# Scaled F16 hi/lo operands in place of F32R for the later token and feature projections, with weights restaged through DRAM

A Trainium2 kernel in Tile, reviewed for correctness before it was run.

## The reference

~~~python
import jax, jax.numpy as jnp
from jax import lax
import numpy as np
D_MODEL = 1024
BATCH = 1
SEQ = 2048
DEPTH = 1
GRID_W = 64
CTX_LEN = 256
D_MIX = D_MODEL
D_ATTN = D_MIX // 2
D_POOL = D_MIX - D_ATTN
MLA_HEADS = 4
QK_NOPE_DIM = 128
QK_ROPE_DIM = 64
QK_HEAD_DIM = QK_NOPE_DIM + QK_ROPE_DIM
V_HEAD_DIM = D_ATTN // MLA_HEADS
Q_LORA_RANK = 256
KV_LORA_RANK = 128
ROPE_AXIS_DIM = QK_ROPE_DIM // 2
ROPE_BASE = 10000.0
POOL_WINDOWS = (2, 4, 8, 16)
POOL_GROUPS = len(POOL_WINDOWS)
POOL_GROUP_DIM = D_POOL // POOL_GROUPS
Q_BLOCK = 128
NORM_EPS = 1e-6
OFF_CQ = 0
OFF_CKV = OFF_CQ + Q_LORA_RANK
OFF_KR = OFF_CKV + KV_LORA_RANK
OFF_GA = OFF_KR + QK_ROPE_DIM
OFF_PIN = OFF_GA + D_ATTN
OFF_GP = OFF_PIN + D_POOL
D_IN_PROJ = OFF_GP + D_POOL
kernel_name = "hymba_mla_pool_adaln_prefix"
def _rms(x, g):
    xf = x.astype(jnp.float32)
    y = xf * lax.rsqrt(jnp.mean(xf * xf, axis=-1, keepdims=True) + NORM_EPS)
    return (y * g.astype(jnp.float32)).astype(x.dtype)
def _rotate_half(x):
    x1, x2 = jnp.split(x, 2, axis=-1)
    return jnp.concatenate([-x2, x1], axis=-1)
def _axial_rope_tables(L):
    rows = L // GRID_W
    row = jnp.repeat(jnp.arange(rows, dtype=jnp.float32), GRID_W)
    col = jnp.tile(jnp.arange(GRID_W, dtype=jnp.float32), rows)
    n_freq = ROPE_AXIS_DIM // 2
    inv = ROPE_BASE ** (-jnp.arange(n_freq, dtype=jnp.float32) / n_freq)
    ang_r = row[:, None] * inv
    ang_c = col[:, None] * inv
    ang = jnp.concatenate([ang_r, ang_r, ang_c, ang_c], axis=-1)
    return jnp.cos(ang), jnp.sin(ang)
def _apply_axial_rope(x, cos, sin):
    xr, xc = jnp.split(x, 2, axis=-1)
    rot = jnp.concatenate([_rotate_half(xr), _rotate_half(xc)], axis=-1)
    c = cos[:, None, :]
    s = sin[:, None, :]
    return (x.astype(jnp.float32) * c + rot.astype(jnp.float32) * s).astype(x.dtype)
def _mla_qkv(u, q_lora_g, w_uq, kv_lora_g, w_ukv, q_norm_g, k_norm_g, rope):
    B, L = u.shape[0], u.shape[1]
    cq = u[..., OFF_CQ:OFF_CKV]
    ckv = u[..., OFF_CKV:OFF_KR]
    k_rope = u[..., OFF_KR:OFF_GA]
    q = (_rms(cq, q_lora_g) @ w_uq).reshape(B, L, MLA_HEADS, QK_HEAD_DIM)
    kv = (_rms(ckv, kv_lora_g) @ w_ukv).reshape(B, L, MLA_HEADS, QK_NOPE_DIM + V_HEAD_DIM)
    k_nope, v = kv[..., :QK_NOPE_DIM], kv[..., QK_NOPE_DIM:]
    k = jnp.concatenate(
        [k_nope, jnp.broadcast_to(k_rope[:, :, None, :], (B, L, MLA_HEADS, QK_ROPE_DIM))], axis=-1)
    q = _rms(q, q_norm_g)
    k = _rms(k, k_norm_g)
    if rope is not None:
        cos, sin = rope
        q = jnp.concatenate([q[..., :QK_NOPE_DIM], _apply_axial_rope(q[..., QK_NOPE_DIM:], cos, sin)], axis=-1)
        k = jnp.concatenate([k[..., :QK_NOPE_DIM], _apply_axial_rope(k[..., QK_NOPE_DIM:], cos, sin)], axis=-1)
    tr = lambda t: jnp.transpose(t, (0, 2, 1, 3))
    return tr(q), tr(k), tr(v)
def _attend(q, k, v):
    B, H, Lq, dk = q.shape
    nb = Lq // Q_BLOCK
    scale = QK_HEAD_DIM ** -0.5
    qb = jnp.transpose(q.reshape(B, H, nb, Q_BLOCK, dk), (2, 0, 1, 3, 4))
    def one(qblk):
        s = jnp.einsum('bhqd,bhkd->bhqk', qblk, k).astype(jnp.float32) * scale
        p = jax.nn.softmax(s, axis=-1)
        return jnp.einsum('bhqk,bhkd->bhqd', p.astype(v.dtype), v)
    o = lax.map(one, qb)
    o = jnp.transpose(o, (1, 3, 0, 2, 4)).reshape(B, Lq, H * v.shape[-1])
    return o
def _multiscale_pool(u, w_pool, pool_scale):
    B, L, _ = u.shape
    ug = u.reshape(B, L, POOL_GROUPS, POOL_GROUP_DIM)
    cs = jnp.concatenate(
        [jnp.zeros((B, 1, POOL_GROUPS, POOL_GROUP_DIM), jnp.float32),
         jnp.cumsum(ug.astype(jnp.float32), axis=1)], axis=1)
    t = jnp.arange(L, dtype=jnp.int32)[:, None]
    w = jnp.array(POOL_WINDOWS, dtype=jnp.int32)[None, :]
    lo = jnp.clip(t - w // 2, 0, L)
    hi = jnp.clip(t - w // 2 + w, 0, L)
    g = jnp.arange(POOL_GROUPS, dtype=jnp.int32)[None, :]
    win_sum = cs[:, hi, g, :] - cs[:, lo, g, :]
    cnt = (hi - lo).astype(jnp.float32)[None, :, :, None]
    pooled = (win_sum / cnt - ug.astype(jnp.float32)).astype(u.dtype)
    y = jnp.einsum('blgc,gcd->blgd', pooled, w_pool).reshape(B, L, D_POOL)
    return y * pool_scale
def _branches(u, mla_out, w_pool, pool_scale):
    gate_a = u[..., OFF_GA:OFF_PIN]
    pool_in = u[..., OFF_PIN:OFF_GP]
    gate_p = u[..., OFF_GP:D_IN_PROJ]
    br_a = jax.nn.silu(gate_a) * mla_out
    br_p = jax.nn.silu(gate_p) * _multiscale_pool(pool_in, w_pool, pool_scale)
    return jnp.concatenate([br_a, br_p], axis=-1)
def setup_inputs(seed: int = 0) -> dict:
    key = jax.random.key(seed)
    ks = jax.random.split(key, 20)
    f32 = jnp.float32
    nrm = lambda k, shape, s: jax.random.normal(k, shape, f32) * s
    return {
        "x": nrm(ks[0], (BATCH, SEQ, D_MODEL), 1.0),
        "c": nrm(ks[1], (BATCH, D_MODEL), 1.0),
        "ctx": nrm(ks[2], (BATCH, CTX_LEN, D_MODEL), 1.0),
        "c_ctx": nrm(ks[3], (D_MODEL,), 1.0),
        "w_mod": nrm(ks[4], (DEPTH, D_MODEL, 3 * D_MODEL), 0.5 * D_MODEL ** -0.5),
        "b_mod": nrm(ks[5], (DEPTH, 3 * D_MODEL), 0.02),
        "norm_g": 1.0 + nrm(ks[6], (DEPTH, D_MODEL), 0.1),
        "w_in": nrm(ks[7], (DEPTH, D_MODEL, D_IN_PROJ), D_MODEL ** -0.5),
        "q_lora_g": 1.0 + nrm(ks[8], (DEPTH, Q_LORA_RANK), 0.1),
        "w_uq": nrm(ks[9], (DEPTH, Q_LORA_RANK, MLA_HEADS * QK_HEAD_DIM), Q_LORA_RANK ** -0.5),
        "kv_lora_g": 1.0 + nrm(ks[10], (DEPTH, KV_LORA_RANK), 0.1),
        "w_ukv": nrm(ks[11], (DEPTH, KV_LORA_RANK, MLA_HEADS * (QK_NOPE_DIM + V_HEAD_DIM)), KV_LORA_RANK ** -0.5),
        "q_norm_g": 1.0 + nrm(ks[12], (DEPTH, QK_HEAD_DIM), 0.1),
        "k_norm_g": 1.0 + nrm(ks[13], (DEPTH, QK_HEAD_DIM), 0.1),
        "w_pool": nrm(ks[14], (DEPTH, POOL_GROUPS, POOL_GROUP_DIM, POOL_GROUP_DIM), POOL_GROUP_DIM ** -0.5),
        "pool_scale": 1.0 + nrm(ks[15], (DEPTH, D_POOL), 0.1),
        "w_out": nrm(ks[16], (DEPTH, D_MIX, D_MODEL), D_MIX ** -0.5),
    }
def reference(x, c, ctx, c_ctx, w_mod, b_mod, norm_g, w_in, q_lora_g, w_uq, kv_lora_g, w_ukv,
              q_norm_g, k_norm_g, w_pool, pool_scale, w_out):
    L = x.shape[1]
    rope = _axial_rope_tables(L)
    for l in range(DEPTH):
        mod = jax.nn.silu(c) @ w_mod[l] + b_mod[l]
        shift, scale, gate = jnp.split(mod, 3, axis=-1)
        mod_c = jax.nn.silu(c_ctx) @ w_mod[l] + b_mod[l]
        shift_c, scale_c, gate_c = jnp.split(mod_c, 3, axis=-1)
        h = _rms(x, norm_g[l]) * (1.0 + scale[:, None, :]) + shift[:, None, :]
        hc = _rms(ctx, norm_g[l]) * (1.0 + scale_c) + shift_c
        u = h @ w_in[l]
        uc = hc @ w_in[l]
        q, k, v = _mla_qkv(u, q_lora_g[l], w_uq[l], kv_lora_g[l], w_ukv[l],
                           q_norm_g[l], k_norm_g[l], rope)
        qc, kc, vc = _mla_qkv(uc, q_lora_g[l], w_uq[l], kv_lora_g[l], w_ukv[l],
                              q_norm_g[l], k_norm_g[l], None)
        k_all = jnp.concatenate([kc, k], axis=2)
        v_all = jnp.concatenate([vc, v], axis=2)
        attn = _attend(q, k_all, v_all)
        y = _branches(u, attn, w_pool[l], pool_scale[l]) @ w_out[l]
        x_new = x + gate[:, None, :] * y
        if l < DEPTH - 1:
            attn_c = _attend(qc, kc, vc)
            yc = _branches(uc, attn_c, w_pool[l], pool_scale[l]) @ w_out[l]
            ctx = ctx + gate_c * yc
        x = x_new
    return x
_drawn_inputs = setup_inputs
def setup_inputs(seed=0):
    import zlib
    import numpy as np
    out = dict(_drawn_inputs(seed))
    spreads = {}
    factors = {'ctx': 8.0,
     'c_ctx': 8.0,
     'b_mod': 5.518,
     'norm_g': 2.944,
     'q_lora_g': 8.0,
     'w_uq': 4.885,
     'kv_lora_g': 8.0,
     'q_norm_g': 8.0,
     'k_norm_g': 8.0,
     'pool_scale': 4.402}
    for name, (base, spread) in spreads.items():
        noise = np.random.default_rng([zlib.crc32(name.encode()), seed]).standard_normal(out[name].shape)
        drawn = base * np.exp(spread * noise) if base else spread * noise
        out[name] = __import__('jax').numpy.asarray(drawn.astype(out[name].dtype))
    for name, factor in factors.items():
        out[name] = (out[name] * factor).astype(out[name].dtype)
    return out
~~~

## The kernel before

This version passed the check below.

Parts that the change does not touch are left out, as marked.

~~~python
from contextlib import ExitStack
import concourse.bass as bass
import concourse.tile as tile
from concourse import mybir
from concourse.masks import make_identity
from concourse._compat import with_exitstack
F32 = mybir.dt.float32
F32R = mybir.dt.float32r
F16 = mybir.dt.float16
AF = mybir.ActivationFunctionType
ALU = mybir.AluOpType
AX = mybir.AxisListType
S, L, D = 2048, 256, 1024
KT = D // 128
H = 4
DN, DR, DV = 128, 64, 128
DQK = DN + DR
QR = 256
NTOK = 448
HB = 256
NKEY = L + S
NJ = NKEY // 128
EPS = 1e-6
SCALE = DQK ** -0.5
KW = 1536
QKG, VG, PG = 2.0 ** 11, 2.0 ** 12, 15.0
LN2 = 0.6931471805599453
BUFS = {"W": 5, "B": 8, "M": 6, "T": 10, "U": 5}
STARTUP = "X0 N0 L0 K0 X1 A0 N1 B0 L1 C0 A1 D0 L2 E0 B1 K1 L3 G0 A2 E1 G1 C1 D1 B2 C2 A3 B3 E2 K2 F0 G2 R0 C3 K3 D2 E3 R1 R2 D3 G3 R3"
KPS = (8, 4, 0, 3)
LO_POOL = ((1, 0), (1, 1))
WLO_POOL = (0, 3)
TOK_ORDER = [(hf, k) for hf in (0, 1, "c", 2, 3, 4, 5, 6, 7) for k in range(2)]
TOK_STEPS = (0, 1, 5, 9, 14, 18, 27, 29, 30, 42, 48, 52, 55, 58, 63, 69, 72, 76)
AT = (0, 0, 2, 4, 6)
X_AT = {0: "c", 11: 2}
PROD_AT = {"c": (3, 3), 2: (16, 1), 4: (35, 3), 6: (54, 1)}
GATE_AT = (25, 3)
KV_AT = 79
Q_AT = 87
ATT_AT = 88
ATT_N = 2
ATT_MAX = 18
LAG = 28
LAG_END, LAG_LAST = 28, 22
K_PF = (3, 5)
WO_AT = (1, 4, 7, 10, 13, 15, 17, 18)
BR_AT = 16
CHUNKS = ((0, 512), (512, 512), (1024, 512), (1536, 512), (2048, 256))
G_A, G_PIN, G_P = 448, 960, 1472
@with_exitstack
def tile_hybrid_block(ctx: ExitStack, tc: tile.TileContext, x, c, cx, c_ctx, w_mod, b_mod, norm_g,
                      w_in, q_lora_g, w_uq, kv_lora_g, w_ukv, q_norm_g, k_norm_g, w_pool,
                      pool_scale, w_out, rope_t, edge_t, out):
    nc = tc.nc
    x, cx, out = x[0], cx[0], out[0]
    w_mod, w_in, w_uq, w_ukv, w_pool, w_out = (w[0] for w in (w_mod, w_in, w_uq, w_ukv, w_pool, w_out))
    b_mod, norm_g, q_lora_g, kv_lora_g = b_mod[0], norm_g[0], q_lora_g[0], kv_lora_g[0]
    q_norm_g, k_norm_g, pool_scale, c = q_norm_g[0], k_norm_g[0], pool_scale[0], c[0]
    cst = ctx.enter_context(tc.tile_pool(name="cst", bufs=1))
    sb = ctx.enter_context(tc.tile_pool(name="sb", bufs=1))
    sm = ctx.enter_context(tc.tile_pool(name="sm", bufs=3))
    ps = ctx.enter_context(tc.tile_pool(name="ps", bufs=1, space=bass.MemoryType.PSUM))
    dr = ctx.enter_context(tc.tile_pool(name="dr", bufs=1, space=bass.MemoryType.DRAM))
    PBUFS = {"A": 5, "X": 2, "O": 1}
    uid = [0]
    def nm(s):
        uid[0] += 1
        return f"{s}{uid[0]}"
    def st(tag, shape, dt=F32):
        return sb.tile([128] + list(shape), dt, tag=tag, bufs=BUFS[tag], name=nm(tag))
    def pt(tag, shape=(512,), dt=F32):
        return ps.tile([128, *shape], dt, tag=tag, bufs=PBUFS[tag], name=nm("p" + tag))
    def small(n, tag):
        return sm.tile([128, n], F32, tag=tag, name=nm(tag))
    def split(src, hi, lo, eng=None):
        a = nc.scalar.activation(out=hi, in_=src, func=AF.Copy)
        (eng or nc.vector).tensor_tensor(out=lo, in0=src, in1=hi if hi.dtype == F16 else hi.bitcast(F32),
                                         op=ALU.subtract)
        return a.ins
    def rsqrt_mean(ssq, n, k, tag, gain=1.0):
        t = small(k, tag + "m")
        nc.vector.tensor_scalar(out=t, in0=ssq, scalar1=1.0 / (n * gain * gain), scalar2=EPS / (gain * gain),
                                op0=ALU.mult, op1=ALU.add)
        r = small(k, tag + "r")
        nc.gpsimd.tensor_tensor(out=r, in0=t, in1=nhalf[:, :k], op=ALU.pow)
        return r
    kd = dr.tile([H, 128, 3, NKEY], F16, name="kd")
    vd = dr.tile([128, NJ, 2, 128], F16, name="vd")
    qd = dr.tile([128, H * 4, 512, 2], F16, name="qd")
    qrd = dr.tile([128, 2 * 4, 512, 2], F16, name="qrd")
    gad = dr.tile([H, 128, S], F32, name="gad")
    brd = dr.tile([2, H, 128, S], F32, name="brd")
    gated = dr.tile([D], F32, name="gated")
    rvd = dr.tile([16, 512], F32, name="rvd")
    ident = cst.tile([128, 128], F32, name="ident")
    make_identity(nc, ident)
    ident16 = cst.tile([128, 128], F16, name="ident16")
    nc.vector.tensor_copy(out=ident16, in_=ident)
    nhalf = cst.tile([128, 8], F32, name="nhalf")
    nc.vector.memset(nhalf, -0.5)
    junk = cst.tile([128, D], mybir.dt.bfloat16, name="junk")
    ones = cst.tile([128, 1], F32, name="ones")
    nc.vector.memset(ones, 1.0)
    queue = []
    def order(a, b, why):
        tc.add_manual_dep(b, a.name, mybir.DependencyInfo(mybir.DependencyClass.NoSync, mybir.DependencyReason.DATA),
                          reason=why)
    def load(out, in_):
        d = nc.sync.dma_start(out=out, in_=in_)
        if queue:
            if queue[-1] is not None:
                order(queue[-1], d.ins, "order of the first loads")
            queue.append(d.ins)
    queue.append(None)
    def to_cols(vecs, name):
        rows = st("T", [128])
        n = 0
        for v in vecs:
            k = v.shape[0] // 128
            load(out=rows[n:n + k, :], in_=v.rearrange("(a b) -> a b", b=128))
            n += k
        p = pt("X")
        nc.tensor.transpose(p[:, :n], rows[0:n, :], ident[0:n, 0:n])
        col = cst.tile([128, n], F32, name=name)
        nc.vector.tensor_copy(out=col, in_=p[:, :n])
        return col
    ccol = to_cols((c, c_ctx), "ccol")
    sc = cst.tile([128, 16], F32, name="sc")
    nc.scalar.activation(out=sc, in_=ccol, func=AF.Silu)
    half_src = {"c": (cx, 0)}
    for i in range(8):
        half_src[i] = (x, i * HB)
    xt = {}
    def load_x(hf):
        src, t0 = half_src[hf]
        t = st("B", [2, D])
        xt[hf] = t
        for k in range(2):
            load(out=t[:, k], in_=src[t0 + k * 128:t0 + (k + 1) * 128, :])
            ssq = small(1, "xs")
            nc.scalar.activation(out=junk, in_=t[:, k], func=AF.Square, accum_out=ssq)
            r = rsqrt_mean(ssq, D, 1, "x")
            nc.vector.tensor_scalar(out=t[:, k], in0=t[:, k], scalar1=r, scalar2=None, op0=ALU.mult)
    FORDER = [(f, g) for g in range(H) for f in (G_PIN, G_P, G_A)]
    wq = []
    def load_w(n):
        f, g = FORDER[n % 12]
        raw = st("M", [KT, 128])
        load(out=raw, in_=w_in[:, f + g * 128:f + (g + 1) * 128].rearrange("(k p) n -> p k n", p=128))
        w = st("B", [2, KT, 128], F32R)
        split(raw, w[:, 0], w[:, 1])
        wq.append(w)
    wth = [st("B", [2304], F32R) for _ in range(2)]
    wtl = st("W", [4608], F32R)
    wtok = [[w[:, 0:1792].rearrange("p (k n) -> p k n", k=4) for w in wth],
            [wtl[:, i * 1792:(i + 1) * 1792].rearrange("p (k n) -> p k n", k=4) for i in range(2)]]
    uk = [wth[0][:, 1792:2304], wtl[:, 3584:4096]]
    def load_wtok(kk):
        raw = st("M", [2, NTOK])
        load(out=raw, in_=w_in[kk * 256:(kk + 1) * 256, 0:NTOK].rearrange("(k p) n -> p k n", p=128))
        k0 = kk % 2 * 2
        split(raw, wtok[0][kk // 2][:, k0:k0 + 2, :], wtok[1][kk // 2][:, k0:k0 + 2, :],
              nc.gpsimd if kk in WLO_POOL else None)
    scv = sc.rearrange("p (s k) -> p k s", k=KT)
    modc = cst.tile([128, 4, 4, 2], F32, name="modc")
    ac, shc = cst.tile([128, KT, 2], F32, name="ac"), cst.tile([128, KT, 2], F32, name="shc")
    accx = [st("M", [2, 512]) for _ in range(2)]
    hT = {}
    for hf in range(2):
        hw = st("W", [2, KT, HB], F32R)
        hT[hf] = (hw[:, 0], hw[:, 1])
    def produce(t, hf, k2):
        si = 1 if hf == "c" else 0
        hi, lo = hT[hf]
        p = pt("X")
        pv = p.rearrange("p (k n) -> p k n", k=2)
        for kk in range(2):
            for k in range(2):
                kt = k2 * 2 + kk
                nc.tensor.transpose(pv[:, kk, k * 128:(k + 1) * 128], t[:, k, kt * 128:(kt + 1) * 128], ident)
        h = st("T", [2, HB])
        for kk in range(2):
            kt = k2 * 2 + kk
            nc.scalar.activation(out=h[:, kk, :], in_=pv[:, kk, :], func=AF.Identity,
                                 scale=ac[:, kt, si:si + 1], bias=shc[:, kt, si:si + 1])
        split(h, hi[:, k2 * 2:k2 * 2 + 2, :], lo[:, k2 * 2:k2 * 2 + 2, :], nc.gpsimd if (hf, k2) in LO_POOL else None)
    def tok_mm(p, hf, k, kts):
        hi, lo = hT[hf]
        c0 = QR if hf == "c" else 0
        for kt in kts:
            wh, wl = (w[kt // 4][:, kt % 4, c0:NTOK] for w in wtok)
            for n, (a, b) in enumerate(((hi, wh), (hi, wl), (lo, wh))):
                nc.tensor.matmul(p[:, c0:NTOK], lhsT=a[:, kt, k * 128:(k + 1) * 128], rhs=b,
                                 start=(kt == 0 and n == 0), stop=(kt == KT - 1 and n == 2))
    tokp = {}
    wms, accs = {}, {}
    def mod_load(b):
        if b < 2:
            w = st("W", [KT, 2, 256])
            ch = [w[:, 2 * k2:2 * k2 + 2] for k2 in range(4)]
        else:
            ch = []
            for i in range(2):
                w = st("B", [4, 2, 256])
                ch += [w[:, 0:2], w[:, 2:4]]
        src = w_mod[:, 0:2 * D].rearrange("(k p) (s n) -> p k s n", p=128, s=2)[:, :, :, b * 256:(b + 1) * 256]
        for k2 in range(KT // 2):
            for s_ in range(2):
                load(out=ch[k2][:, :, s_], in_=src[:, 2 * k2:2 * k2 + 2, 1 - s_])
        wms[b] = [t.rearrange("p k s n -> p k (s n)") for t in ch]
    def mod_sums(b):
        wm, k0 = wms[b], KPS[b]
        accs[b] = st("T", [512])
        for k in range(k0, KT):
            o = accs[b]
            if k == k0:
                nc.vector.tensor_scalar(out=o, in0=wm[k // 2][:, k % 2, :], scalar1=scv[:, k, 0:1], scalar2=None, op0=ALU.mult)
            else:
                nc.vector.scalar_tensor_tensor(out=o, in0=wm[k // 2][:, k % 2, :], scalar=scv[:, k, 0:1], in1=o,
                                               op0=ALU.mult, op1=ALU.add)
            o = accx[b // 2][:, b % 2, :]
            t = o if k == k0 else st("T", [512])
            nc.scalar.activation(out=t, in_=wm[k // 2][:, k % 2, :], func=AF.Copy, scale=scv[:, k, 1:2])
            if k > k0:
                nc.gpsimd.tensor_tensor(out=o, in0=o, in1=t, op=ALU.add)
    def mod_cols(b, s, mcv):
        sl = slice(2 * b, 2 * b + 2)
        nc.vector.tensor_tensor(out=modc[:, b, :, s], in0=mcv, in1=modc[:, b, :, s], op=ALU.add)
        nc.vector.scalar_tensor_tensor(out=ac[:, sl, s], in0=modc[:, b, 0:2, s], scalar=1.0, in1=normc[:, sl],
                                       op0=ALU.add, op1=ALU.mult)
        nc.vector.tensor_copy(out=shc[:, sl, s], in_=modc[:, b, 2:4, s])
    def mod_sum(b):
        wm, k0 = wms[b], KPS[b]
        mc = pt("X")
        mcv = mc[:, 0:8].rearrange("p (k s) -> p k s", s=2)
        if k0:
            mp = pt("O")
            for k in range(k0):
                nc.tensor.matmul(mp[0:2, :], lhsT=scv[:, k, :], rhs=wm[k // 2][:, k % 2, :], start=(k == 0),
                                 stop=(k == k0 - 1))
            mrow = st("T", [512])
            nc.scalar.copy(out=mrow[0:2, :], in_=mp[0:2, :])
        for i in range(4):
            if k0:
                nc.tensor.matmul(mcv[:, i, :], lhsT=mrow[0:2, i * 128:(i + 1) * 128], rhs=ident[0:2, 0:2],
                                 start=True, stop=(k0 == KT))
            if k0 < KT:
# ... lines 249 to 286 left out
    def load_rest(n):
# ... lines 288 to 294 left out
        elif n < 3:
# ... lines 296 to 299 left out
            raw = raw[:, 0:H * DQK]
            load(out=raw, in_=w_uq[k * 128:(k + 1) * 128, :])
            nc.vector.tensor_scalar(out=raw, in0=raw, scalar1=qlc[:, k:k + 1], scalar2=None, op0=ALU.mult)
            split(raw, w[:, 0, k, :], w[:, 1, k, :])
        else:
            raw = raw[:, 0:512].rearrange("p (g d) -> p g d", g=H)
            load(out=raw, in_=w_pool.rearrange("g c d -> c g d"))
            split(raw, wph, wpl)
    act = {"L": mod_load, "X": load_x, "N": vec_cols, "K": load_wtok, "F": load_w, "R": load_rest,
           "A": lambda b: KPS[b] < KT and mod_sums(b), "B": mod_sum,
           "C": lambda b: produce(xt[0], 0, b), "E": lambda b: produce(xt[1], 1, b),
           "D": lambda b: first_tok(b, 0), "G": lambda b: first_tok(b, 1)}
# ... lines 312 to 315 left out
    edge = cst.tile([128, 4, 16], F32, name="edge")
    nc.sync.dma_start(out=edge, in_=edge_t.partition_broadcast(128))
    gr = cst.tile([128, 2, 2, DR], F32, name="gr")
# ... lines 319 to 329 left out
    nc.vector.tensor_copy(out=gpm[:, 0, DN:256].rearrange("p (a b) -> p a b", a=2), in_=gall[:, :, DN:])
    nc.vector.tensor_scalar(out=gpm[:, 1], in0=gpm[:, 0], scalar1=-1.0, scalar2=None, op0=ALU.mult)
    gmx = cst.tile([128, 2, 4], F32, name="gmx")
    nc.vector.tensor_reduce(out=gmx, in_=gpm.rearrange("p s (a b) -> p s a b", a=4), op=ALU.max, axis=AX.X)
    gm = cst.tile([128, 8], F32, name="gm")
    nc.vector.tensor_tensor(out=gm[:, 0:4], in0=gmx[:, 0], in1=gmx[:, 1], op=ALU.max)
    nc.vector.tensor_tensor(out=gm[:, 0:1], in0=gm[:, 0:1], in1=gm[:, 1:2], op=ALU.max)
    nc.vector.tensor_scalar(out=gm[:, 2:4], in0=gm[:, 2:4], scalar1=1e-18, scalar2=None, op0=ALU.max)
    nc.vector.tensor_tensor(out=gm[:, 4:5], in0=gm[:, 2:3], in1=gm[:, 3:4], op=ALU.mult)
    nc.vector.tensor_tensor(out=gm[:, 4:5], in0=gm[:, 4:5], in1=gm[:, 0:1], op=ALU.max)
    nc.vector.tensor_scalar(out=gm[:, 6:7], in0=gm[:, 4:5], scalar1=SCALE / QKG ** 2, scalar2=None, op0=ALU.mult)
    nc.vector.tensor_scalar(out=gm[:, 7:8], in0=gm[:, 4:5], scalar1=-SCALE / QKG ** 2, scalar2=None, op0=ALU.mult)
    nc.vector.reciprocal(out=gm[:, 4:5], in_=gm[:, 4:5])
    nc.vector.reciprocal(out=gm[:, 5:6], in_=gm[:, 2:3])
    nc.vector.tensor_tensor(out=gm[:, 3:4], in0=gm[:, 2:3], in1=gm[:, 4:5], op=ALU.mult)
    escale, nescale = gm[:, 6:7], gm[:, 7:8]
    gqk = cst.tile([128, 1], F32, name="gqk")
    nc.vector.tensor_scalar(out=gqk, in0=qkc[:, 0:1], scalar1=qkc[:, 1:2], scalar2=gm[:, 4:5], op0=ALU.mult, op1=ALU.mult)
    for i, f in ((0, gm[:, 5:6]), (1, gm[:, 3:4])):
        nc.vector.tensor_scalar(out=gr[:, i], in0=gr[:, i], scalar1=f, scalar2=None, op0=ALU.mult)
    def prod(hf):
        if hf not in xt:
            load_x(hf)
        t = xt.pop(hf)
        hw = st("W", [2, KT, HB], F32R)
        hT[hf] = (hw[:, 0], hw[:, 1])
        for k2 in range(KT // 2):
            produce(t, hf, k2)
            yield
    def tok(hf, k):
        is_c = hf == "c"
        c0 = QR if is_c else 0
        j = k if is_c else 2 + hf * 2 + k
        n16 = j - 2
        q0 = n16 // 8 * 256 + n16 % 2 * 128 + n16 % 8 // 2 * 32
        p = tokp.pop((hf, k), None)
        if p is None:
            p = pt("A")
            tok_mm(p, hf, k, range(KT))
        u = st("T", [NTOK])
        nc.scalar.copy(out=u[:, c0:NTOK], in_=p[:, c0:NTOK])
        yield
        if not is_c:
            cs = st("U", [2, DR])
            nc.sync.dma_start(out=cs, in_=rope_t[hf * 2 + k])
            tab = st("U", [4, DR])
            nc.gpsimd.tensor_tensor(out=tab.rearrange("p (a b) d -> p a b d", a=2), in0=gr,
                                    in1=cs.unsqueeze(1).broadcast_to([128, 2, 2, DR]), op=ALU.mult)
        ssq = small(3, "us")
        for i, (a, b) in enumerate(((0, 256), (256, 384), (384, 448))):
            if i or not is_c:
                nc.scalar.activation(out=junk[:, a:b], in_=u[:, a:b], func=AF.Square, accum_out=ssq[:, i:i + 1])
        rkv = rsqrt_mean(ssq[:, 1:2], 128, 1, "kv")
        nc.vector.tensor_scalar(out=u[:, 256:384], in0=u[:, 256:384], scalar1=rkv, scalar2=None, op0=ALU.mult)
        kr = sm.tile([128, DR], F32, tag="krp", bufs=2, name=nm("kr"))
        if is_c:
            nc.gpsimd.tensor_tensor(out=kr, in0=u[:, 384:448], in1=kg, op=ALU.mult)
        else:
            rq = rsqrt_mean(ssq[:, 0:1], QR, 1, "cq")
            nc.vector.tensor_scalar(out=u[:, 0:256], in0=u[:, 0:256], scalar1=rq, scalar2=None, op0=ALU.mult)
            kr2 = sm.tile([128, DR], F32, tag="krq", bufs=2, name=nm("kr2"))
            nc.gpsimd.tensor_tensor(out=kr, in0=u[:, 384:448], in1=tab[:, 2, :], op=ALU.mult)
            uv = u[:, 384:448].rearrange("p (a b c) -> p a b c", a=2, b=2)
            sv = tab[:, 3, :].rearrange("p (a b c) -> p a b c", a=2, b=2)
            kv2 = kr2.rearrange("p (a b c) -> p a b c", a=2, b=2)
            for b in range(2):
                nc.gpsimd.tensor_tensor(out=kv2[:, :, b, :], in0=uv[:, :, 1 - b, :], in1=sv[:, :, b, :], op=ALU.mult)
            nc.gpsimd.tensor_tensor(out=kr, in0=kr, in1=kr2, op=ALU.add)
        yield
        first = 2 if is_c else 0
        tp = pt("X")
        for i in range(first, 3):
            nc.tensor.transpose(tp[:, i * 128:(i + 1) * 128], u[:, i * 128:(i + 1) * 128], ident)
        lh, ll = st("T", [3, 128], F32R), st("T", [3, 128], F32R)
        tv = tp[:, 0:384].rearrange("p (i n) -> p i n", i=3)
        split(tv[:, first:], lh[:, first:], ll[:, first:])
        yield
        vp = st("T", [2, 128], F16)
        nc.scalar.activation(out=vp[:, 0], in_=u[:, 256:384], func=AF.Copy, scale=VG)
        nc.vector.scalar_tensor_tensor(out=vp[:, 1], in0=u[:, 256:384], scalar=VG, in1=vp[:, 0],
                                       op0=ALU.mult, op1=ALU.subtract)
        nc.sync.dma_start(out=vd[:, j], in_=vp)
        kp = pt("A")
        for n, (a, w) in enumerate(((lh, 0), (lh, 1), (ll, 0))):
            nc.tensor.matmul(kp, lhsT=a[:, 2, :], rhs=uk[w], start=(n == 0), stop=(n == 2))
        k4 = kp.rearrange("p (h n) -> p h n", h=H)
        sk = small(H, "sk")
        kn = st("T", [H, 128])
        krs = st("U", [H, DR])
        krp = st("U", [H, 2, DR], F16)
        for h in range(H):
            nc.scalar.activation(out=junk[:, 0:128], in_=k4[:, h], func=AF.Square, accum_out=sk[:, h:h + 1])
        nc.vector.tensor_scalar(out=sk, in0=sk, scalar1=ssq[:, 2:3], scalar2=None, op0=ALU.add)
        rk = rsqrt_mean(sk, DQK, H, "k", QKG)
        nc.vector.tensor_tensor(out=kn, in0=k4, in1=rk.unsqueeze(2).broadcast_to([128, H, 128]), op=ALU.mult)
# ... lines 425 to 428 left out
        if not is_c:
# ... lines 430 to 446 left out
            m2 = st("U", [H, DR])
            nc.gpsimd.tensor_tensor(out=m1, in0=qs[:, :, DN:], in1=tab[:, 0:1, :].broadcast_to([128, H, DR]),
                                    op=ALU.mult)
            for a in range(2):
                for b in range(2):
                    o = a * 32 + b * 16
                    s = DN + a * 32 + (1 - b) * 16
                    nc.gpsimd.tensor_tensor(out=m2[:, :, o:o + 16], in0=qs[:, :, s:s + 16],
                                            in1=tab[:, 1:2, o:o + 16].broadcast_to([128, H, 16]), op=ALU.mult)
            nc.gpsimd.tensor_tensor(out=m1, in0=m1, in1=m2, op=ALU.add)
        yield
        tp = pt("X")
        for h in range(H):
            nc.tensor.transpose(tp[:, h * 128:(h + 1) * 128], kn[:, h, :], ident)
        kh, kl = st("T", [H, 128], F16), st("T", [H, 128], F16)
        khf, klf = kh.rearrange("p h n -> p (h n)"), kl.rearrange("p h n -> p (h n)")
        nc.scalar.activation(out=khf, in_=tp, func=AF.Identity, scale=gqk)
        nc.vector.scalar_tensor_tensor(out=klf, in0=tp, scalar=gqk, in1=khf, op0=ALU.mult, op1=ALU.subtract)
        nc.sync.dma_start(out=kd[:, :, 0, ksl].rearrange("h p n -> p h n"), in_=kh)
        nc.sync.dma_start(out=kd[:, :, 1, ksl].rearrange("h p n -> p h n"), in_=kl)
        tk = pt("X", (H, 128), F16)
        for h in range(H):
            nc.tensor.transpose(tk[:, h], krp[:, h].rearrange("p c d -> p (c d)"), ident16)
        rk3 = st("U", [H, 128], F16)
        nc.vector.tensor_copy(out=rk3, in_=tk)
        nc.sync.dma_start(out=kd[:, :, 2, ksl].rearrange("h p n -> p h n"), in_=rk3)
        if is_c:
            return
        tp = pt("X")
        for h in range(H):
            nc.tensor.transpose(tp[:, h * 128:(h + 1) * 128], qs[:, h, 0:DN], ident)
        qo = st("T", [512, 2], F16)
        split(tp, qo[:, :, 0], qo[:, :, 1])
        nc.sync.dma_start(out=qd[:, :, q0:q0 + 32].rearrange("p b n c -> p b (n c)"),
                          in_=qo.rearrange("p (b n) c -> p b (n c)", n=32))
        tp = pt("X")
        for i in range(2):
            nc.tensor.transpose(tp[:, i * 128:(i + 1) * 128],
                                m1[:, 2 * i:2 * i + 2, :].rearrange("p h n -> p (h n)"), ident)
        qro = st("U", [256, 2], F16)
        split(tp[:, 0:256], qro[:, :, 0], qro[:, :, 1])
        nc.sync.dma_start(out=qrd[:, :, q0:q0 + 32].rearrange("p b n c -> p b (n c)"),
                          in_=qro.rearrange("p (b n) c -> p b (n c)", n=32))
    pinc = cst.tile([128, H, 16], F32, name="pinc")
    nc.vector.memset(pinc, 0.0)
    gpc = cst.tile([128, H, 8], F32, name="gpc")
    nc.vector.memset(gpc, 0.0)
    def feat_mm(n, halves, got):
        if n + 2 < 48:
            load_w(n + 2)
        w = wq.pop(0)
        p = pt("A")
        for i, hf in enumerate(halves):
            hi, lo = hT[hf]
            m = 0
            for kt in range(KT):
                for a, b in ((0, hi), (0, lo), (1, hi)):
                    nc.tensor.matmul(p[:, i * HB:(i + 1) * HB], lhsT=w[:, a, kt, :], rhs=b[:, kt, :],
                                     start=(m == 0), stop=(m == 23))
                    m += 1
            if i == 0:
                yield
        got.append(p)
    def feat(b):
        halves = (2 * b, 2 * b + 1)
        t0 = b * 512
        last = t0 + 512 == S
        o0 = max(t0 - 8, 0)
        o1 = S if last else t0 + 504
        a, e = o0 - t0 + 16, o1 - t0 + 16
        for g in range(H):
            got = []
            pin = st("T", [536])
            nc.gpsimd.tensor_copy(out=pin[:, 0:16], in_=pinc[:, g, :])
            yield from feat_mm(b * 12 + g * 3, halves, got)
            nc.scalar.copy(out=pin[:, 16:528], in_=got.pop())
            if last:
                nc.gpsimd.memset(pin[:, 528:536], 0.0)
            else:
                nc.gpsimd.tensor_copy(out=pinc[:, g, :], in_=pin[:, 512:528])
            rng = {g + 1: (a, e)}
            for m in range(g + 1, 1, -1):
                hh = 2 ** (m - 2)
                rng[m - 1] = (rng[m][0] - hh, rng[m][1] + hh)
            cur = pin
            for m in range(1, g + 2):
                lo_, hi_ = rng[m]
                nxt = st("T", [536])
                dl, dh = (1, 0) if m == 1 else (2 ** (m - 2), 2 ** (m - 2))
                nc.vector.tensor_tensor(out=nxt[:, lo_:hi_], in0=cur[:, lo_ - dl:hi_ - dl],
                                        in1=cur[:, lo_ + dh:hi_ + dh], op=ALU.add)
                cur = nxt
            if b == 0:
                nc.vector.tensor_tensor(out=cur[:, 16:24], in0=cur[:, 16:24], in1=edge[:, g, 0:8], op=ALU.mult)
            if last:
                nc.vector.tensor_tensor(out=cur[:, 520:528], in0=cur[:, 520:528], in1=edge[:, g, 8:16], op=ALU.mult)
            nc.vector.scalar_tensor_tensor(out=cur[:, a:e], in0=cur[:, a:e], scalar=1.0 / 2 ** (g + 1),
                                           in1=pin[:, a:e], op0=ALU.mult, op1=ALU.subtract)
            ph, pl = st("T", [536], F32R), st("T", [536], F32R)
            split(cur[:, a:e], ph[:, a:e], pl[:, a:e])
            yield
            gp = st("T", [520])
            nc.gpsimd.tensor_copy(out=gp[:, 0:8], in_=gpc[:, g, :])
            yield from feat_mm(b * 12 + g * 3 + 1, halves, got)
            nc.scalar.activation(out=gp[:, 8:520], in_=got.pop(), func=AF.Silu)
            if not last:
                nc.gpsimd.tensor_copy(out=gpc[:, g, :], in_=gp[:, 512:520])
            yield
            yield from feat_mm(b * 12 + g * 3 + 2, halves, got)
            ga = st("T", [512])
            nc.scalar.activation(out=ga, in_=got.pop(), func=AF.Silu)
            nc.sync.dma_start(out=gad[g, :, t0:t0 + 512], in_=ga)
            n0 = a
            while n0 < e:
                n1 = e if e - n0 <= 512 else n0 + 260
                pp = pt("O")
                for n, (w, r) in enumerate(((wph, ph), (wph, pl), (wpl, ph))):
                    nc.tensor.matmul(pp[:, 0:n1 - n0], lhsT=w[:, g, :], rhs=r[:, n0:n1],
                                     start=(n == 0), stop=(n == 2))
                bo = st("T", [512])
                nc.vector.scalar_tensor_tensor(out=bo[:, 0:n1 - n0], in0=pp[:, 0:n1 - n0], scalar=psc[:, g:g + 1],
                                               in1=gp[:, n0 - 8:n1 - 8], op0=ALU.mult, op1=ALU.mult)
                nc.sync.dma_start(out=brd[1, g, :, t0 + n0 - 16:t0 + n1 - 16], in_=bo[:, 0:n1 - n0])
                n0 = n1
            yield
    def gate_row():
        acc = st("M", [D])
        for k in range(KT):
            yield
            wr = st("M", [D])
            nc.sync.dma_start(out=wr, in_=w_mod[k * 128:(k + 1) * 128, 2 * D:3 * D])
            if k == 0:
                nc.vector.tensor_scalar(out=acc, in0=wr, scalar1=sc[:, 0:1], scalar2=None, op0=ALU.mult)
            else:
                nc.vector.scalar_tensor_tensor(out=acc, in0=wr, scalar=sc[:, k:k + 1], in1=acc,
                                               op0=ALU.mult, op1=ALU.add)
        yield
        g = st("M", [D])
        bm = st("M", [D])
        nc.sync.dma_start(out=bm[0:1, :], in_=b_mod[2 * D:3 * D].unsqueeze(0))
        for n in range(2):
            p = pt("X")
            nc.tensor.matmul(p[0:1, :], lhsT=ones, rhs=acc[:, n * 512:(n + 1) * 512], start=True, stop=True)
            nc.vector.tensor_tensor(out=g[0:1, n * 512:(n + 1) * 512], in0=p[0:1, :],
                                    in1=bm[0:1, n * 512:(n + 1) * 512], op=ALU.add)
        nc.sync.dma_start(out=gated.unsqueeze(0), in_=g[0:1, :])
    def run(*gens):
        for g in gens:
            for _ in g:
                pass
    plan = {}
    for key, s0 in zip(TOK_ORDER, TOK_STEPS):
        g = tok(*key)
        if key in tokp:
            next(g)
        for d in AT:
            plan.setdefault(s0 + d, []).insert(0, g)
    for hf, (s0, d) in PROD_AT.items():
        g = prod(hf)
        for i in range(4):
            plan.setdefault(s0 + d * i, []).append(g)
    g = ctx_cols()
    for i in range(5):
        plan.setdefault(i, []).append(g)
    g = gate_row()
    for i in range(10):
        plan.setdefault(GATE_AT[0] + GATE_AT[1] * i, []).append(g)
    K, V, qop = {}, [], {}
    def load_k(h, tiles=(0, 1)):
        for i in tiles:
            n = min(KW, NKEY - i * KW)
            t = st("B", [3, n], F16)
            nc.sync.dma_start(out=t, in_=kd[h, :, :, i * KW:i * KW + n])
            K.setdefault(h, []).append(t)
    wuv = []
    def load_v():
        t = st("B", [NJ, 2, 128], F16)
        nc.sync.dma_start(out=t, in_=vd)
        V.append(t)
        raw, w = st("T", [512]), st("M", [2, 512], F32R)
        nc.sync.dma_start(out=raw.rearrange("p (h n) -> p h n", h=H),
                          in_=w_ukv.rearrange("p (h t n) -> p t h n", h=H, t=2)[:, 1])
        nc.vector.tensor_scalar(out=raw, in0=raw, scalar1=kvlc, scalar2=1.0 / VG, op0=ALU.mult, op1=ALU.mult)
        split(raw, w[:, 0], w[:, 1])
        wuv.append(w)
    def load_q(blk):
        h, qb = blk
        t = st("M", [2, 512, 2], F16)
        r0 = (h % 2) * 64
        nc.sync.dma_start(out=t[:, 0], in_=qd[:, h * 4 + qb])
# ... lines 637 to 641 left out
    NP = 2 * len(blocks)
    TP, RS = {}, {}
    def flat(t):
        return t.rearrange("p a b c d -> p (a b c d)")
    def ksegs(c0, w):
        segs = []
        while w:
            i, o = divmod(c0, KW)
            n = min(w, KW - o)
            segs.append((i, o, n))
            c0, w = c0 + n, w - n
        return segs
    def scores(p, i):
        blk = blocks[p // 2]
        kt, q = K[blk[0]], qop[blk]
        if i == 0:
            if p < 2:
                tbuf.append(st("W", [4, 2, NJ, 32]))
            TP[p] = tbuf[p % 2]
        mx = small(8, "mx")
        sp = []
        for n, (c0, w) in enumerate(CHUNKS):
            b = pt("A" if n < 4 else "X")
            s0 = 0
            for ki, o, sn in ksegs(c0, w):
# ... lines 667 to 705 left out
    O = {}
# ... lines 707 to 755 left out
    def norm(n):
# ... lines 757 to 763 left out
        rr = sm.tile([4, 128], F32, tag="rr", bufs=2, name=nm("rr"))
# ... lines 765 to 773 left out
        return ga, rb
    def gate_norm(ga, rb):
        m = nc.gpsimd.tensor_tensor(out=ga.rearrange("p (r n) -> p r n", n=16),
                                    in0=ga.rearrange("p (r n) -> p r n", n=16),
# ... lines 778 to 797 left out
    def load_wo(a, b):
# ... lines 799 to 801 left out
        wraw[a, b] = raw
    def wo_pair(key, raw, tag):
        if tag == "W":
            w = st("W", [2, 4, 512], F32R)
# ... lines 806 to 853 left out
    PER = 10
    WO_PF = {26: (0, 0), 27: (0, 1), 28: (1, 0), 29: (1, 1)}
# ... lines 856 to 880 left out
    FORM = ((1, "A00", "B00"), (6, "S2", "T2"), (5, "S1", "T1"), (7, "S3", "T3"), (2, "A01", "B10"),
            (3, "S4", "B11"), (4, "A11", "T4"))
    pairs, op_last = [], []
    def load_pair(t2):
# ... lines 885 to 888 left out
        return br, xr
    def close(t2, xr, k, n, o, c0=0, c1=512, ops=(ALU.mult, ALU.add)):
        last = t2 == 7 and (k, n) == (1, 0)
        eng = nc.vector if last else nc.gpsimd
# ... lines 893 to 897 left out
        nc.sync.dma_start(out=out[r0:r0 + 128, n * 512 + c0:n * 512 + c1], in_=xr[:, k, n, c0:c1])
    def products(b, c, w, first, last_, c0=0, c1=512, kts=range(4)):
        for kt in kts:
            for m, (x0, x1) in enumerate(((0, 0), (0, 1), (1, 0))):
                nc.tensor.matmul(b[:, c0:c1], lhsT=c[:, x0, kt, :], rhs=w[x1][:, kt, c0:c1],
                                 start=(first and kt == kts[0] and m == 0), stop=(last_ and kt == kts[-1] and m == 2))
    def operand(src):
        c = st("M", [2, 4, 128], F32R)
        nc.scalar.activation(out=c[:, 0], in_=src, func=AF.Copy)
# ... lines 907 to 933 left out
    def out_pair(t2, v, xr, early={}):
        def add(b, a, c0=0, c1=512):
            o = st("T", [512])
            nc.vector.tensor_tensor(out=o[:, c0:c1], in0=b[:, c0:c1], in1=a[:, c0:c1], op=ALU.add)
# ... lines 938 to 1029 left out
_INS = ['x', 'c', 'ctx', 'c_ctx', 'w_mod', 'b_mod', 'norm_g', 'w_in', 'q_lora_g', 'w_uq', 'kv_lora_g',
        'w_ukv', 'q_norm_g', 'k_norm_g', 'w_pool', 'pool_scale', 'w_out']
_TABS = ('rope_t', 'edge_t')
def _shape_tables():
    import numpy as np
    row = np.repeat(np.arange(S // 64, dtype=np.float32), 64)
    colp = np.tile(np.arange(64, dtype=np.float32), S // 64)
# ... lines 1037 to 1050 left out
def kernel(**inputs):
# ... lines 1052 to 1060 left out
    for name, a in vals:
        arrays[f"in_{name}_dram"] = a
        args.append(nc.dram_tensor(f"in_{name}_dram", a.shape, _mybir.dt.from_np(a.dtype), kind="ExternalInput").ap())
    args.append(nc.dram_tensor("out_0_dram", (1, S, D), F32, kind="ExternalOutput").ap())
# ... lines 1065 to 1069 left out
~~~

## The change

The first two half-blocks keep their F32R hi/lo products, while the context rows and half-blocks 2 to 7 use F16 hi/lo pairs. Weights and modulated activations are multiplied by a factor of 2^15 over a norm bound, so that F16 cannot overflow, and the PSUM copies multiply by the inverse. Each feature weight is split to F16 once during the first feature block, stored in `wd`, and reloaded in the three later blocks. The token weights are reloaded and split into one resident F16 tile by a generator spread over the plan's steps, and `hT` moves from `W` slots to half-size `B` tiles.

~~~diff
--- before.py
+++ after.py
@@ -33,10 +33,11 @@
 TOK_ORDER = [(hf, k) for hf in (0, 1, "c", 2, 3, 4, 5, 6, 7) for k in range(2)]
 TOK_STEPS = (0, 1, 5, 9, 14, 18, 27, 29, 30, 42, 48, 52, 55, 58, 63, 69, 72, 76)
 AT = (0, 0, 2, 4, 6)
 X_AT = {0: "c", 11: 2}
-PROD_AT = {"c": (3, 3), 2: (16, 1), 4: (35, 3), 6: (54, 1)}
+PROD_AT = {"c": (6, 3), 2: (16, 1), 4: (35, 3), 6: (54, 1)}
 GATE_AT = (25, 3)
+TW_AT = (12, 2)
 KV_AT = 79
 Q_AT = 87
 ATT_AT = 88
 ATT_N = 2
@@ -92,8 +93,9 @@
     gad = dr.tile([H, 128, S], F32, name="gad")
     brd = dr.tile([2, H, 128, S], F32, name="brd")
     gated = dr.tile([D], F32, name="gated")
     rvd = dr.tile([16, 512], F32, name="rvd")
+    wd = dr.tile([12, 128, 2, KT, 128], F16, name="wd")
     ident = cst.tile([128, 128], F32, name="ident")
     make_identity(nc, ident)
     ident16 = cst.tile([128, 128], F16, name="ident16")
     nc.vector.tensor_copy(out=ident16, in_=ident)
@@ -101,8 +103,14 @@
     nc.vector.memset(nhalf, -0.5)
     junk = cst.tile([128, D], mybir.dt.bfloat16, name="junk")
     ones = cst.tile([128, 1], F32, name="ones")
     nc.vector.memset(ones, 1.0)
+    ones2 = cst.tile([128, 128], F32, name="ones2")
+    nc.vector.memset(ones2, 1.0)
+    ssw = cst.tile([128, 20], F32, name="ssw")
+    scl = cst.tile([128, 16], F32, name="scl")
+    unscl = cst.tile([128, 14], F32, name="unscl")
+    acs, shs = cst.tile([128, KT, 2], F32, name="acs"), cst.tile([128, KT, 2], F32, name="shs")
     queue = []
     def order(a, b, why):
         tc.add_manual_dep(b, a.name, mybir.DependencyInfo(mybir.DependencyClass.NoSync, mybir.DependencyReason.DATA),
                           reason=why)
@@ -143,15 +151,72 @@
             r = rsqrt_mean(ssq, D, 1, "x")
             nc.vector.tensor_scalar(out=t[:, k], in0=t[:, k], scalar1=r, scalar2=None, op0=ALU.mult)
     FORDER = [(f, g) for g in range(H) for f in (G_PIN, G_P, G_A)]
     wq = []
+    wraw16 = {}
     def load_w(n):
+        if n >= 12:
+            w = st("M", [2, KT, 128], F16)
+            load(out=w, in_=wd[n % 12])
+            wq.append(w)
+            return
         f, g = FORDER[n % 12]
         raw = st("M", [KT, 128])
         load(out=raw, in_=w_in[:, f + g * 128:f + (g + 1) * 128].rearrange("(k p) n -> p k n", p=128))
         w = st("B", [2, KT, 128], F32R)
         split(raw, w[:, 0], w[:, 1])
+        wraw16[n] = raw
         wq.append(w)
+    def scale_of(c, cols, bound=1.0):
+        p = pt("X")
+        nc.tensor.matmul(p[:, 0:cols.stop - cols.start], lhsT=ones2, rhs=ssw[:, cols], start=True, stop=True)
+        t = small(1, "sca")
+        nc.vector.reduce_sum(t, p[:, 0:cols.stop - cols.start], axis=AX.X)
+        nc.vector.tensor_scalar(out=t, in0=t, scalar1=bound * 2.0 ** -30, scalar2=1e-30, op0=ALU.mult, op1=ALU.add)
+        nc.gpsimd.tensor_tensor(out=scl[:, c:c + 1], in0=t, in1=nhalf[:, 0:1], op=ALU.pow)
+    def unscale(c, a, b):
+        nc.vector.tensor_tensor(out=unscl[:, c:c + 1], in0=scl[:, a:a + 1], in1=scl[:, b:b + 1], op=ALU.mult)
+        nc.vector.reciprocal(out=unscl[:, c:c + 1], in_=unscl[:, c:c + 1])
+    def split16(src, hi, lo, scale):
+        nc.scalar.activation(out=hi, in_=src, func=AF.Copy, scale=scale)
+        nc.vector.scalar_tensor_tensor(out=lo, in0=src, scalar=scale, in1=hi, op0=ALU.mult, op1=ALU.subtract)
+    def square(src, c, scale=1.0):
+        n = 1
+        for k in src.shape[1:]:
+            n *= k
+        o = junk[:, 0:n]
+        if len(src.shape) == 3:
+            o = o.rearrange("p (a b) -> p a b", a=src.shape[1])
+        nc.scalar.activation(out=o, in_=src, func=AF.Square, scale=scale, accum_out=ssw[:, c:c + 1])
+    def store_w16(n):
+        raw = wraw16.pop(n)
+        square(raw, n)
+        yield
+        scale_of(n, slice(n, n + 1))
+        unscale(n, n, 13)
+        w = st("M", [2, KT, 128], F16)
+        split16(raw, w[:, 0], w[:, 1], scl[:, n:n + 1])
+        nc.sync.dma_start(out=wd[n], in_=w)
+    def mod_scale(si):
+        for i, v in enumerate((ac, shc)):
+            square(v[:, :, si], 16 + 2 * si + i, (32.0, 1.0)[i])
+        scale_of(13 + si, slice(16 + 2 * si, 18 + 2 * si), 2.0)
+        for o, v in ((acs, ac), (shs, shc)):
+            nc.vector.tensor_scalar(out=o[:, :, si], in0=v[:, :, si], scalar1=scl[:, 13 + si:14 + si], scalar2=None,
+                                    op0=ALU.mult)
+    wt16 = []
+    def tok_weights():
+        scale_of(12, slice(12, 16))
+        for si in range(2):
+            unscale(12 + si, 12, 13 + si)
+        w = st("W", [2, KT, NTOK], F16)
+        wt16.append(w)
+        for kk in range(4):
+            yield
+            raw = st("M", [2, NTOK])
+            load(out=raw, in_=w_in[kk * 256:(kk + 1) * 256, 0:NTOK].rearrange("(k p) n -> p k n", p=128))
+            k = slice(2 * kk, 2 * kk + 2)
+            split16(raw, w[:, 0, k], w[:, 1, k], scl[:, 12:13])
     wth = [st("B", [2304], F32R) for _ in range(2)]
     wtl = st("W", [4608], F32R)
     wtok = [[w[:, 0:1792].rearrange("p (k n) -> p k n", k=4) for w in wth],
             [wtl[:, i * 1792:(i + 1) * 1792].rearrange("p (k n) -> p k n", k=4) for i in range(2)]]
@@ -161,8 +226,9 @@
         load(out=raw, in_=w_in[kk * 256:(kk + 1) * 256, 0:NTOK].rearrange("(k p) n -> p k n", p=128))
         k0 = kk % 2 * 2
         split(raw, wtok[0][kk // 2][:, k0:k0 + 2, :], wtok[1][kk // 2][:, k0:k0 + 2, :],
               nc.gpsimd if kk in WLO_POOL else None)
+        square(raw, 12 + kk)
     scv = sc.rearrange("p (s k) -> p k s", k=KT)
     modc = cst.tile([128, 4, 4, 2], F32, name="modc")
     ac, shc = cst.tile([128, KT, 2], F32, name="ac"), cst.tile([128, KT, 2], F32, name="shc")
     accx = [st("M", [2, 512]) for _ in range(2)]
@@ -181,16 +247,20 @@
                 nc.tensor.transpose(pv[:, kk, k * 128:(k + 1) * 128], t[:, k, kt * 128:(kt + 1) * 128], ident)
         h = st("T", [2, HB])
         for kk in range(2):
             kt = k2 * 2 + kk
+            g_, s_ = (acs, shs) if hi.dtype == F16 else (ac, shc)
             nc.scalar.activation(out=h[:, kk, :], in_=pv[:, kk, :], func=AF.Identity,
-                                 scale=ac[:, kt, si:si + 1], bias=shc[:, kt, si:si + 1])
+                                 scale=g_[:, kt, si:si + 1], bias=s_[:, kt, si:si + 1])
         split(h, hi[:, k2 * 2:k2 * 2 + 2, :], lo[:, k2 * 2:k2 * 2 + 2, :], nc.gpsimd if (hf, k2) in LO_POOL else None)
     def tok_mm(p, hf, k, kts):
         hi, lo = hT[hf]
         c0 = QR if hf == "c" else 0
         for kt in kts:
-            wh, wl = (w[kt // 4][:, kt % 4, c0:NTOK] for w in wtok)
+            if hi.dtype == F16:
+                wh, wl = (wt16[0][:, i, kt, c0:NTOK] for i in range(2))
+            else:
+                wh, wl = (w[kt // 4][:, kt % 4, c0:NTOK] for w in wtok)
             for n, (a, b) in enumerate(((hi, wh), (hi, wl), (lo, wh))):
                 nc.tensor.matmul(p[:, c0:NTOK], lhsT=a[:, kt, k * 128:(k + 1) * 128], rhs=b,
                                  start=(kt == 0 and n == 0), stop=(kt == KT - 1 and n == 2))
     tokp = {}
@@ -350,9 +420,9 @@
     def prod(hf):
         if hf not in xt:
             load_x(hf)
         t = xt.pop(hf)
-        hw = st("W", [2, KT, HB], F32R)
+        hw = st("B", [2, KT, HB], F16)
         hT[hf] = (hw[:, 0], hw[:, 1])
         for k2 in range(KT // 2):
             produce(t, hf, k2)
             yield
@@ -366,9 +436,13 @@
         if p is None:
             p = pt("A")
             tok_mm(p, hf, k, range(KT))
         u = st("T", [NTOK])
-        nc.scalar.copy(out=u[:, c0:NTOK], in_=p[:, c0:NTOK])
+        if hT[hf][0].dtype == F16:
+            nc.scalar.activation(out=u[:, c0:NTOK], in_=p[:, c0:NTOK], func=AF.Copy,
+                                 scale=unscl[:, 12 + is_c:13 + is_c])
+        else:
+            nc.scalar.copy(out=u[:, c0:NTOK], in_=p[:, c0:NTOK])
         yield
         if not is_c:
             cs = st("U", [2, DR])
             nc.sync.dma_start(out=cs, in_=rope_t[hf * 2 + k])
@@ -494,8 +568,10 @@
     def feat_mm(n, halves, got):
         if n + 2 < 48:
             load_w(n + 2)
         w = wq.pop(0)
+        w16 = store_w16(n) if n < 12 else iter(())
+        next(w16, None)
         p = pt("A")
         for i, hf in enumerate(halves):
             hi, lo = hT[hf]
             m = 0
@@ -504,8 +580,9 @@
                     nc.tensor.matmul(p[:, i * HB:(i + 1) * HB], lhsT=w[:, a, kt, :], rhs=b[:, kt, :],
                                      start=(m == 0), stop=(m == 23))
                     m += 1
             if i == 0:
+                next(w16, None)
                 yield
         got.append(p)
     def feat(b):
         halves = (2 * b, 2 * b + 1)
@@ -518,9 +595,10 @@
             got = []
             pin = st("T", [536])
             nc.gpsimd.tensor_copy(out=pin[:, 0:16], in_=pinc[:, g, :])
             yield from feat_mm(b * 12 + g * 3, halves, got)
-            nc.scalar.copy(out=pin[:, 16:528], in_=got.pop())
+            un = [unscl[:, g * 3 + i:g * 3 + i + 1] if b else 1.0 for i in range(3)]
+            nc.scalar.activation(out=pin[:, 16:528], in_=got.pop(), func=AF.Copy, scale=un[0])
             if last:
                 nc.gpsimd.memset(pin[:, 528:536], 0.0)
             else:
                 nc.gpsimd.tensor_copy(out=pinc[:, g, :], in_=pin[:, 512:528])
@@ -547,15 +625,15 @@
             yield
             gp = st("T", [520])
             nc.gpsimd.tensor_copy(out=gp[:, 0:8], in_=gpc[:, g, :])
             yield from feat_mm(b * 12 + g * 3 + 1, halves, got)
-            nc.scalar.activation(out=gp[:, 8:520], in_=got.pop(), func=AF.Silu)
+            nc.scalar.activation(out=gp[:, 8:520], in_=got.pop(), func=AF.Silu, scale=un[1])
             if not last:
                 nc.gpsimd.tensor_copy(out=gpc[:, g, :], in_=gp[:, 512:520])
             yield
             yield from feat_mm(b * 12 + g * 3 + 2, halves, got)
             ga = st("T", [512])
-            nc.scalar.activation(out=ga, in_=got.pop(), func=AF.Silu)
+            nc.scalar.activation(out=ga, in_=got.pop(), func=AF.Silu, scale=un[2])
             nc.sync.dma_start(out=gad[g, :, t0:t0 + 512], in_=ga)
             n0 = a
             while n0 < e:
                 n1 = e if e - n0 <= 512 else n0 + 260
@@ -589,8 +667,11 @@
             nc.tensor.matmul(p[0:1, :], lhsT=ones, rhs=acc[:, n * 512:(n + 1) * 512], start=True, stop=True)
             nc.vector.tensor_tensor(out=g[0:1, n * 512:(n + 1) * 512], in0=p[0:1, :],
                                     in1=bm[0:1, n * 512:(n + 1) * 512], op=ALU.add)
         nc.sync.dma_start(out=gated.unsqueeze(0), in_=g[0:1, :])
+    def iter_call(f, *a):
+        f(*a)
+        yield
     def run(*gens):
         for g in gens:
             for _ in g:
                 pass
@@ -604,11 +685,16 @@
     for hf, (s0, d) in PROD_AT.items():
         g = prod(hf)
         for i in range(4):
             plan.setdefault(s0 + d * i, []).append(g)
+    mod_scale(0)
+    plan.setdefault(5, []).append(iter_call(mod_scale, 1))
     g = ctx_cols()
     for i in range(5):
         plan.setdefault(i, []).append(g)
+    g = tok_weights()
+    for i in range(5):
+        plan.setdefault(TW_AT[0] + TW_AT[1] * i, []).append(g)
     g = gate_row()
     for i in range(10):
         plan.setdefault(GATE_AT[0] + GATE_AT[1] * i, []).append(g)
     K, V, qop = {}, [], {}
~~~

## The check

The check is the build for the chip, then a run in the instruction-level simulator with its race detector on. The run must end, and the outputs must be finite and agree with the reference within bounds. The ways it can end:

A. it passes
B. a data race: two accesses to the same memory (SBUF, PSUM or DRAM) that nothing orders, a PSUM bank conflict among them
C. a semaphore race: a wait that different increments can meet, or an increment or clear that is not ordered with a wait and can change what the wait sees
D. deadlock or hang: instructions wait on each other for ever, whether the build finds the cycle, the simulator stops, or the run times out
E. NaN or inf turns up in an output or on the way
F. wrong values: finite, but they differ from the reference by more than the check allows
G. a read of memory that was never written or still holds another tile's data, or an access out of bounds
H. the build refuses the kernel: no space, an operand or instruction that the hardware rules do not allow, or a check of the builder such as low-precision accumulation
I. the chip stops the program with an error

## The review, before the run

**Plan order (highest risk).** Every `prod` is now F16: `hw = st("B", [2, KT, HB], F16)`. That includes `prod("c")`, so `tok("c", k)` takes the new branch in `tok_mm` and reads `wt16[0]`.

- `TOK_ORDER` zipped with `TOK_STEPS` puts ("c",0) at step 14 and ("c",1) at 18. With `AT = (0, 0, 2, 4, 6)`, the first `next`, which issues `tok_mm` over `range(KT)`, falls at step 14.
- `TW_AT = (12, 2)` gives `tok_weights` steps 12, 14, 16, 18 and 20. The call at 12 computes scales, appends the tile and stops at the `yield` that precedes the first load. Chunk kk=0 is written at 14, kk=1 at 16, kk=2 at 18, kk=3 at 20.
- Within step 14, token generators enter by `.insert(0, g)` and `tok_weights` by `.append`, so the token work runs first.

`wt16[0]` therefore exists as a Python object, with no IndexError, but no instruction has written any of it when the matmul `rhs=b` for kt=0 is traced. Tile orders a read after earlier writes; it cannot make this read wait for a load traced later. The later write becomes a WAR successor. The tile has no slot before its first write; if a slot were assigned, it would be recycled `W` storage. ("c",1) at 18 also precedes kk=2 and kk=3.

**Second fault of the same kind.** `PROD_AT["c"]` moved from (3,3), steps 3, 6, 9, 12, to (6,3), steps 6, 9, 12, 15. The fourth `produce`, kt 6 and 7, is now at 15, after the step-14 `tok_mm` that reads `a[:, kt, ...]` for kt 6 and 7. The old schedule finished at 12. `TOK_STEPS` is unchanged, and both kinds of entry sit in the same `plan`, so the loop left out cannot swap steps 14 and 15.

**Context scale.** `ctx_cols` occupies steps 0 to 4, `mod_scale(1)` step 5, `prod("c")` starts at 6. Safe.

**`wd` in DRAM.** `store_w16(n)` runs in `feat_mm(n)` for n < 12. `load_w(n+12)` is called from `feat_mm(n+10)`, so each store precedes its load. Safe.

**Columns.** `ssw` uses 0–11, 12–15, 16–19 of 20. `scl` uses 0–14 of 16. `unscl` uses 0–13 of 14, and `12 + is_c` selects the image or context column correctly.

**PSUM.** `scale_of` takes one `X` bank, writes it with a single start/stop matmul, and reads it at once. It holds no `X` tile across a yield. Safe.

**`M` slots (6).** In block 0, raw n, n+1, n+2, the F16 store tile and one `tok_weights` raw make five, counting only tiles shown. Around step 52, three reloaded weights with `acc`, `g` and `bm` make six, again counting only tiles shown. From step 87, three weights, `wuv` and the query tiles are among those that share six. This is tight, and part of that code is not shown, so a slot deadlock is possible.

**`B` slots (8).** Near step 16: `wth[0]`, three weights, `hT["c"]`, `xt[2]`, `hT[2]` make seven. Fits.

**Numerics.** The scaled sources are bounded by 2^15 through the Frobenius norm. For activations, |xn| ≤ 32 and (a+b)² ≤ 2(a²+b²) give the same bound. Typical weights land near 90 and activations near 20, so the low halves keep ample F16 resolution. `unscl` inverts the right pair of scales. Safe.

**Shapes.** `junk` holds 1024 columns, and the squares need 1024, 896 or 8. The F16 `M` tile is 4 KB, equal to the existing slot. The `W` weight tile is 14 KB against 18 KB.

The place that deserves the least trust is `TW_AT` together with `PROD_AT["c"]` against the unchanged `TOK_STEPS`. The first visible failure should be the read of the unwritten token-weight tile. Whether the build or the simulator reports it is the remaining doubt.

A 4%, B 1%, C 1%, D 14%, E 4%, F 4%, G 62%, H 9%, I 1%

Forecast: G

## The result

The version read memory that it had not written, or went out of bounds.

~~~text
RuntimeError: Attempt to read data for sbuf tensor W330_1716 (id: 285) accessed memory that's potentially conflicting with
  - W34_206 (line 72, id: 52)
~~~

## The repair

A later version passed the same check. Against the failing version:

~~~diff
--- before.py
+++ after.py
@@ -28,21 +28,21 @@
 BUFS = {"W": 5, "B": 8, "M": 6, "T": 10, "U": 5}
 STARTUP = "X0 N0 L0 K0 X1 A0 N1 B0 L1 C0 A1 D0 L2 E0 B1 K1 L3 G0 A2 E1 G1 C1 D1 B2 C2 A3 B3 E2 K2 F0 G2 R0 C3 K3 D2 E3 R1 R2 D3 G3 R3"
 KPS = (8, 4, 0, 3)
 LO_POOL = ((1, 0), (1, 1))
 WLO_POOL = (0, 3)
 TOK_ORDER = [(hf, k) for hf in (0, 1, "c", 2, 3, 4, 5, 6, 7) for k in range(2)]
 TOK_STEPS = (0, 1, 5, 9, 14, 18, 27, 29, 30, 42, 48, 52, 55, 58, 63, 69, 72, 76)
 AT = (0, 0, 2, 4, 6)
 X_AT = {0: "c", 11: 2}
-PROD_AT = {"c": (6, 3), 2: (16, 1), 4: (35, 3), 6: (54, 1)}
+PROD_AT = {"c": (6, 2), 2: (16, 1), 4: (35, 3), 6: (54, 1)}
 GATE_AT = (25, 3)
-TW_AT = (12, 2)
+TW_AT = (5, 2)
 KV_AT = 79
 Q_AT = 87
 ATT_AT = 88
 ATT_N = 2
 ATT_MAX = 18
 LAG = 28
 LAG_END, LAG_LAST = 28, 22
 K_PF = (3, 5)
 WO_AT = (1, 4, 7, 10, 13, 15, 17, 18)
~~~

## Why

**The fault.** Two schedule constants place writes of the context rows' operands after the matmul that reads them.

`TOK_ORDER` zipped with `TOK_STEPS` gives ("c", 0) step 14 and ("c", 1) step 18. `AT = (0, 0, 2, 4, 6)` puts the plan's first `next` of each generator at that generator's own step. No context product exists in `tokp`, so that `next` runs `tok_mm(p, hf, k, range(KT))`. `prod("c")` now makes `hw = st("B", [2, KT, HB], F16)`, so `tok_mm` takes the new branch and reads `wt16[0][:, i, kt, c0:NTOK]` for all eight kt.

`TW_AT = (12, 2)` calls `tok_weights` at steps 12, 14, 16, 18 and 20. The call at 12 computes the scales, executes `wt16.append(w)` and stops at the `yield` before the first load. Chunk kk, which is kt 2kk and 2kk+1, is written at 14, 16, 18 and 20.

Token generators enter a step by `.insert(0, g)` and `tok_weights` by `.append`. In list order, the step-14 matmul is therefore traced before any chunk is written. The loop that runs the plan is left out. Even if it ran the list differently, kt 2 to 7 would still be unwritten at step 14.

`wt16[0]` exists as a Python object, so Python raises nothing. Tile can make a read follow only writes already traced. The later writes become successors of the read.

**The message.** `W330_1716` carries tag `W`. After startup, the shown code makes a `W` tile before attention only in `tok_weights`, so it is almost certainly `wt16[0]`.

For `W34_206`, the names can be counted: T1, pX2, B3, B4, then `wtl` is W5, the two `accx` tiles are M6 and M7, and `hT` takes W8 and W9. `W34` is none of these. The remaining startup `W` tiles in the code shown are the two from `mod_load(0)` and `mod_load(1)`. The read thus reached bytes still belonging to the earlier tile whose slot `W330` had received.

**A second fault of the same kind.** `PROD_AT` entry `"c": (6, 3)` runs `produce` at 6, 9, 12 and 15. The call at 15 writes kt 6 and 7 of `hT["c"]`, which the step-14 matmul also reads. The old (3, 3) ended at 12. The message names only the `W` tile, so this one was not reported.

**The repair.** `TW_AT = (5, 2)` calls `tok_weights` at 5, 7, 9, 11 and 13, so all four chunks are traced before step 14. That removes the reported read of unwritten bytes. `mod_scale(1)` is also at step 5 and is appended earlier, so in list order `unscale(13, 12, 14)` still finds `scl` column 14 written.

`"c": (6, 2)` runs `produce` at 6, 8, 10 and 12, which removes the second fault. Both lines cure, because the reads now follow the writes and Tile can order them. Nothing in the check is silenced, and the diff has no other line.

**Not settled.** The message does not say which kt was being read, nor which token index. Changing `TW_AT` alone was not run. By the step count it would leave the read of kt 6 and 7 of `hT["c"]` before their write.

## On a chip

Yes, by inference from the code and not run: the matmul would multiply whatever the recycled slot held, probably F32 `w_mod` data taken as F16, giving wrong or non-finite context keys and values. The Trainium skill's architecture overview says that engines run in parallel and synchronise only through semaphores; none would make this matmul wait for a write traced after it.

## The review in hindsight

The review was right in cause and letter. What decided it was laying `TOK_STEPS` and `TW_AT` on one axis and noticing that the first call of `tok_weights` writes nothing of the weight tile: "stops at the `yield` that precedes the first load". It also found the second late write, the `produce` at step 15, and the repair changes exactly the two constants it named as least trustworthy.

One real flaw is small. For step 14 it rested "no instruction has written any of it" on the order inside a step, while the loop that runs the plan is left out. It had listed chunks 1 to 3 at 16, 18 and 20, but did not draw from this that the fault is independent of that order.

On its remaining doubt, whether build or simulator reports it, the message refuses a read of data, which fits the simulator, but it does not name the stage. The `M` slot question that it left open is not what failed.

## What to carry to other kernels

When work is spread over a hand-written step plan, write producers and consumers of each buffer on one axis of steps, chunk by chunk, and check that each chunk's write precedes the first read of that chunk. Count generator calls by what each one does up to its `yield`, since the first may only allocate. Changing which buffer an existing consumer reads, or stretching a producer's stride, calls for the same check even where the consumer's own steps are untouched. Tile orders a read only after writes already traced, so a tile object that exists is no sign that it holds data.
